# A change to a kernel

A Trainium2 kernel in raw Bass. Each change is traced through the code before it is run; then its result is given, and at the end why.

## The inputs

From the reference program:

~~~python
D_MODEL = 1024
BATCH = 1
SEQ = 256
DEPTH = 2
N_MEM = 256
N_A_LAYERS = DEPTH // 2
N_B_LAYERS = DEPTH - N_A_LAYERS
QBLOCK = 128
TOK_HEADS = 12
HEAD_DIM = 64
MEM_HEADS = 4
MEM_HEAD_DIM = 64
TOK_WIDTH = TOK_HEADS * HEAD_DIM
MEM_WIDTH = MEM_HEADS * MEM_HEAD_DIM
MIX_WIDTH = TOK_WIDTH + MEM_WIDTH
MLA_Q_RANK = 256
MLA_KV_RANK = 128
MLA_NOPE = 64
MLA_ROPE = 32
MLA_V = HEAD_DIM
ROPE_THETA = 10000.0
MLA_IN = MLA_Q_RANK + MLA_KV_RANK + MLA_ROPE + MEM_WIDTH
NSA_GROUPS = 2
NSA_HPG = TOK_HEADS // NSA_GROUPS
NSA_BRANCHES = 3
CMP_LEN = 32
CMP_STRIDE = 16
CMP_HIDDEN = 256
SEL_LEN = 64
SEL_TOPK = 16
WINDOW = 512
NSA_IN = TOK_WIDTH + TOK_HEADS * NSA_BRANCHES + MEM_WIDTH
NSA_KV = NSA_BRANCHES * 2 * NSA_GROUPS * HEAD_DIM
D_FF = 2816
DN_ALPHA = (2 * DEPTH) ** 0.25
DN_BETA = (8 * DEPTH) ** -0.25
LN_EPS = 1e-5
RMS_EPS = 1e-6
NEG = -1e30
FORCE_BONUS = 1e4
N_MIXERS = 2
N_A_LAYERS_2 = (DEPTH + N_MIXERS - 1) // N_MIXERS
N_B_LAYERS_2 = DEPTH // N_MIXERS
def setup_inputs(seed=0):
    out = dict(first_inputs(seed))
    for name, value in second_inputs(seed + 1).items():
        if name != "x":
            out[name + "_2"] = value
    return out
def setup_inputs(seed=0):
    import zlib
    import numpy as np
    out = dict(_drawn_inputs(seed))
    spreads = {}
    factors = {'mla_q_norm_g': 8.0,
     'mla_kv_norm_g': 8.0,
     'cmp_pos': 3.388,
     'cmp_b1': 8.0,
     'norm_g_2': 3.07,
     'hg_norm_g_2': 8.0,
     'lru_b_a_2': 50.492,
     'lru_b_x_2': 36.223,
     'final_g_2': 8.694,
     'lru_conv_b_2': 3.328}
    for name, (base, spread) in spreads.items():
        noise = np.random.default_rng([zlib.crc32(name.encode()), seed]).standard_normal(out[name].shape)
        drawn = base * np.exp(spread * noise) if base else spread * noise
        out[name] = __import__('jax').numpy.asarray(drawn.astype(out[name].dtype))
    for name, factor in factors.items():
        out[name] = (out[name] * factor).astype(out[name].dtype)
    return out
~~~

## The kernel

This version passes the check below. Parts that the changes do not touch are left out, as marked.

~~~python
import math
from contextlib import ExitStack
import numpy as np
import concourse.bass as bass
from concourse import mybir
F32 = mybir.dt.float32
U32 = mybir.dt.uint32
BF16 = mybir.dt.bfloat16
R32 = mybir.dt.float32r
ALU = mybir.AluOpType
ACT = mybir.ActivationFunctionType
AXIS = mybir.AxisListType
P = 128
T = 256
DM = 1024
KC = DM // P
TT = T // P
DEPTH = 2
D_FF = 2816
FT = D_FF // P
HEADS, HD = 12, 64
# ... lines 22 to 30 left out
PEER_HEADS, NKEYS, TOPK = 8, 128, 16
# ... lines 32 to 35 left out
PIECE = 2048
SLOTS = 6
HALF = PIECE // 2
TILE_SLOTS = 6
Q_TILES = 2 * PEER_HEADS
U_TILES = Q_TILES
V_TILES = Q_TILES + NKEYS
LAYER_TILES = Q_TILES + 2 * NKEYS
N_TILES = DEPTH * LAYER_TILES
AHEAD = 3
GROUP = 4
# ... lines 47 to 53 left out
def piece_base(name):
    at = 0
# ... lines 56 to 61 left out
def columns(parts):
    at, where = 0, {}
# ... lines 64 to 67 left out
PARAMS, N_PARAMS = columns(
# ... lines 69 to 71 left out
CONSTS, N_CONSTS = columns([("identity", P), ("mean", P), ("iota", P), ("ones", P), ("eps", 2)])
ATTN, N_ATTN = columns(
# ... lines 74 to 98 left out
def build(nc, stream, tiles_in, keys_in, ada_in, c_in, xT_in, params_in, consts_in, attn_in, masks_in, out):
    ctx = ExitStack()
    with ctx:
# ... lines 102 to 104 left out
        def S(name):
            if name not in semaphores:
                semaphores[name] = ctx.enter_context(nc.semaphore(name))
            return semaphores[name]
        ring = sb("ring", [P, SLOTS, PIECE])
        ring_at = nc.sbuf_base - 4 * SLOTS * PIECE
        ring_low = nc.alloc_sbuf_tensor_at("ring_low", [P, SLOTS, PIECE], F32,
                                           offset=nc.sbuf_base - 4 * SLOTS * PIECE)
        arena = sb("arena", [P, NKEYS * T])
        arena_at = nc.sbuf_base - 4 * NKEYS * T
        xT = sb("xT", [P, KC, T])
# ... lines 116 to 127 left out
        identity = consts[:, CONSTS["identity"]:CONSTS["identity"] + P]
# ... lines 129 to 133 left out
        def param(name, i):
            at = PARAMS[name] + i
            return params[:, at:at + 1]
        def carve(at, *shape, memory=arena):
            n = math.prod(shape)
            view = memory[:, at:at + n]
            if len(shape) == 2:
                return view.rearrange("p (a b) -> p a b", b=shape[1])
            if len(shape) == 3:
                return view.rearrange("p (a b c) -> p a b c", b=shape[1], c=shape[2])
            assert len(shape) == 1
            return view
        class Place:
            def __init__(self, at, end, memory=arena):
                self.at, self.end, self.memory = at, end, memory
            def take(self, *shape):
                at = self.at
                self.at += math.prod(shape)
                assert self.at <= self.end, (self.at, self.end)
                return carve(at, *shape, memory=self.memory)
        LATE = NKEYS * T - 2 * KC * T
        z = carve(LATE, KC, T)
        squares = carve(LATE + KC * T, KC, T)
        std = squares[:, 0, :]
        rstd = squares[:, 1, :]
        n_parts = 4 * HALF + 2 * KC * T + 8 * T
        rounded = nc.alloc_sbuf_tensor_at("rounded", [P, n_parts], F32, offset=arena_at + 4 * NKEYS // 2 * T)
        parts = Place(0, n_parts, rounded)
        w_high = parts.take(4, HALF)
# ... lines 163 to 166 left out
        n_dense = AHEAD * HALF + 8 * T
        dense_at = TILE_SLOTS * HALF
        dense = Place(0, n_dense, nc.alloc_sbuf_tensor_at("dense", [P, n_dense], F32, offset=ring_at + 4 * dense_at))
        tile_high = dense.take(AHEAD, HALF)
        gate_rows_at = dense_at + dense.at
        expert_high = dense.take(4, T)
        expert_low = dense.take(4, T)
        ring_words = ring[:, :, :].rearrange("p s w -> p (s w)")
        rows = Place(gate_rows_at, SLOTS * PIECE, ring_words)
        first_rows = rows.take(2, GROUP, NKEYS)
        second_rows = rows.take(2, GROUP, NKEYS)
        late_act = rows.take(2, T)
        a = Place(0, LATE)
        attn = a.take(N_ATTN)
        masks = a.take(N_MASKS)
        masks_end = a.at
# ... lines 183 to 187 left out
        phase = a.at
# ... lines 189 to 195 left out
        vh = a.take(TT, HEADS * HD)
# ... lines 197 to 209 left out
        ada = Place(phase, NKEYS // 2 * T)
# ... lines 211 to 213 left out
        b = Place(phase, LATE)
        z2 = b.take(2 * GROUPS, T)
        cmp_in = b.take(2, 16, GROUPS * N_CMP)
        cmp_hid = b.take(2, 2, GROUPS * N_CMP)
        peer_keys = carve(BEFORE * T - 16 * NKEYS, 16, NKEYS)
        def attn_const(name, n):
# ... lines 220 to 225 stand in the diff
        tile_done = S("tile_done")
        def mm(out, lhsT, rhs, start, stop):
            return nc.tensor.matmul(out, lhsT, rhs, start=start, stop=stop, skip_group_check=True)
        def arrive(pe, q, turns=0):
            pe.wait_ge(piece_loaded[q % SLOTS], 16 * (q // SLOTS + 1) + 16 * turns)
# ... lines 231 to 235 left out
        def split_mm(out, q, i, b, k, high, low, start, stop):
            wh = w_high[:, 2 * (i % 2) + b, k * P:(k + 1) * P].bitcast(R32)
            wl = ring_low[:, q % SLOTS, b * HALF + k * P:b * HALF + (k + 1) * P].bitcast(R32)
            xh, xl = high.bitcast(R32), low.bitcast(R32)
            mm(out, wh, xh, start, False)
            mm(out, wh, xl, False, False)
            return mm(out, wl, xh, False, stop)
        def part_base(stage):
            return 2 * FFN_PIECES * stage
        def tile_words(t, memory=ring):
            s = t % TILE_SLOTS
            return memory[:, s // 2, s % 2 * HALF:(s % 2 + 1) * HALF]
        def tile_mm(out, t, k, high, low, start, stop):
            cols = slice(k * P, (k + 1) * P)
            wh = tile_high[:, t % AHEAD, cols].bitcast(R32)
            wl = tile_words(t, ring_low)[:, cols].bitcast(R32)
            xh, xl = high.bitcast(R32), low.bitcast(R32)
            mm(out, wh, xh, start, False)
            mm(out, wh, xl, False, False)
            return mm(out, wl, xh, False, stop)
        def project_pair(q, bank, src, ready=None):
            w = slot(q, 2, KC, P)
            for f in range(2):
                for k in range(KC):
                    if f == 0 and ready is not None:
                        ready(k)
                    last = mm(bank[:, f * T:(f + 1) * T], w[:, f, k, :], src[:, k, :], k == 0, k == KC - 1)
# ... lines 263 to 265 left out
        def _(sp):
            def load(q, s):
                sp.dma_start(ring[:, s, :], stream[q]).then_inc(piece_loaded[s], 16)
            sp.dma_start(xT[:, :, :], xT_in).then_inc(S("x_loaded"), 16)
# ... lines 270 to 282 left out
            def load_tile(t, turns=0):
                sp.dma_start(tile_words(t), tiles_in[t + TILE_SLOTS * turns])\
                    .then_inc(tile_loaded[t % TILE_SLOTS], 16)
            def experts(l):
                t0 = LAYER_TILES * l
                end = PIECES_BEFORE[l]
                for t in range(t0, t0 + TILE_SLOTS):
# ... lines 290 to 295 left out
                loops = (LAYER_TILES - TILE_SLOTS) // TILE_SLOTS
                with sp.Fori(0, loops) as i:
                    for s in range(TILE_SLOTS):
                        t = t0 + TILE_SLOTS + s
                        sp.wait_ge(tile_done, i * TILE_SLOTS + (t - TILE_SLOTS + 1))
                        load_tile(t, i)
                for t in range(t0 + (loops + 1) * TILE_SLOTS, t0 + LAYER_TILES):
                    sp.wait_ge(tile_done, t - TILE_SLOTS + 1)
                    load_tile(t)
            experts(0)
            sp.wait_ge(tile_done, LAYER_TILES)
# ... lines 307 to 319 left out
        def unit(kind, h, tt):
            half = HD * (h % 2)
            u = dict(head=h, tt=tt, half=half, kind=kind, gate=None)
            cols = slice(tt * P, (tt + 1) * P)
            if kind == "mla":
                w = P * (tt + 1)
                u.update(w=w, q=qh[0:96, h, cols], k=kh[0:96, h, 0:w], bias=("future", NEG),
                         v=[vh[:, s, h * HD:(h + 1) * HD] for s in range(tt + 1)])
            elif kind == "mem":
                r = slice(half, half + HD)
                u.update(w=T, q=q_mem[r, h // 2, cols], k=k_mem[r, h // 2, :], bias=None,
                         v=[v_mem[:, s, h * HD:(h + 1) * HD] for s in range(TT)])
            else:
                g, r = h // HPG, slice(half, half + HD)
                branch = ("cmp", "sel", "win").index(kind)
                u.update(q=qh[r, h // 2, cols], gate=gate_t[:, tt, 3 * h + branch:3 * h + branch + 1])
# ... lines 336 to 338 left out
                else:
                    w = P * (tt + 1)
                    base = g * HD + (GROUPS * HD if kind == "win" else 0)
                    u.update(w=w, k=(ksel if kind == "sel" else kwin)[r, g, 0:w],
                             bias=("distance", slope),
                             v=[vsw[:, s, base:base + HD] for s in range(tt + 1)])
# ... lines 345 to 402 left out
        pr.at = BEFORE * T
# ... lines 404 to 418 left out
        def _(pe):
# ... lines 420 to 433 left out
            def ffn(m):
                q0 = piece_base(f"ffn{m}")
                t0 = FT * m
# ... lines 437 to 449 left out
                def last_down(i, n, tile):
# ... lines 451 to 453 left out
                    for d in range(KC):
# ... lines 455 to 460 left out
                        if d % 2 == 1:
                            last.then_inc(*((S("bank_summed"), 1) if d < KC - 1 else (piece_done, 1)))
# ... lines 463 to 511 left out
            def attend(m):
                us, u0 = UNITS[m], UNIT_BASE[m]
                for n in range(len(us) + 4):
                    if n < len(us):
# ... lines 516 to 521 left out
                        mm(B[n % 2][:, 0:u["w"]], u["q"], u["k"], True, True).then_inc(S("scores_filled"), 1)
# ... lines 523 to 550 left out
            def mla_projections():
                q0 = piece_base("mla_in")
                for i in range(3):
                    arrive(pe, q0 + i)
                    project_pair(q0 + i, B[i], xT, normed(0) if i == 0 else None).then_inc(piece_done, 1)
# ... lines 556 to 558 left out
                mm(B[3][:, T:2 * T], mean_mat, c_sq[:, 2, :], True, True).then_inc(S("latent_sums"), 1)
# ... lines 560 to 563 left out
                for i in range(6):
                    bank = B[i % 4]
# ... lines 566 to 594 left out
            def shared_keys():
                q0 = piece_base("nsa_kv")
                for i in range(4):
                    arrive(pe, q0 + i)
                    project_pair(q0 + i, B[i], xT, normed(2) if i == 0 else None).then_inc(piece_done, 1)
# ... lines 600 to 628 left out
            def nsa_projections():
                q0 = piece_base("nsa_in")
                for i in range(4):
                    arrive(pe, q0 + i)
                    project_pair(q0 + i, B[i], xT, normed(3) if i == 0 else None).then_inc(piece_done, 1)
# ... lines 634 to 640 left out
            def hgrn():
# ... lines 642 to 647 left out
                for li in range(8):
                    i = li % 4
                    arrive(pe, q0 + 12 + li)
                    if li < 4:
                        w = slot(q0 + 12 + i, KC, T)
                        for s in range(TT):
                            for k in range(KC):
                                last = mm(Y[i][:, s * T:(s + 1) * T], hT[:, k, s * P:(s + 1) * P], w[:, k, :],
                                          k == 0, k == KC - 1)
                    else:
                        pe.wait_ge(S("hg_values"), i + 1)
                        last = project_pair(q0 + 12 + li, Y[i], hT)
# ... lines 660 to 664 left out
                    for b4 in range(4):
                        if li >= 1:
                            pe.wait_ge(S("hg_merged"), 4 * (li - 1) + b4 + 1)
                        for j in range(4):
                            last = mm(B[b4][:, j * P:(j + 1) * P], kk[:, 4 * b4 + j, :], qq[:, 4 * b4 + j, :],
# ... lines 670 to 672 left out
                for b4 in range(4):
                    pe.wait_ge(S("hg_gates"), b4 + 1)
                    for j in range(4):
                        hc = 4 * b4 + j
                        other = hc + 1 - 2 * (hc % 2)
                        last = mm(Y[b4][:, j * P:(j + 1) * P], hg_ek[0][:, hc, :], hg_eq[0][:, other, :],
# ... lines 679 to 681 left out
                for b4 in range(4):
                    pe.wait_ge(S("hg_far"), b4 + 1)
                    for j in range(4):
# ... lines 685 to 687 left out
                        mm(dst, hg_v[:, c, h * P:(h + 1) * P], hg_near[:, hc, :], True, False)
                        last = mm(dst, hg_v[:, 1 - c, h * P:(h + 1) * P], hg_far[:, 2 * h + 1 - c, :],
                                  False, True)
                    last.then_inc(S("hg_o_filled"), 1)
                for b4 in range(4):
                    pe.wait_ge(S("hg_o_squares"), b4 + 1)
                    last = mm(Y[b4][:, :], mean_mat, hg_far[:, 4 * b4:4 * b4 + 4, :].rearrange("p a t -> p (a t)"),
# ... lines 695 to 697 left out
                for i in range(4):
                    arrive(pe, q0 + i)
                    for f in range(2):
                        for k in range(KC):
                            if i == 0 and f == 0:
                                pe.wait_ge(S("hg_out_ready"), k + 1)
                            last = mm(Y[i][:, f * T:(f + 1) * T], slot(q0 + i, 2, KC, P)[:, f, k, :],
                                      hT[:, k, :], k == 0, k == KC - 1)
                    last.then_inc(piece_done, 1)
            def lru():
# ... lines 708 to 715 left out
                for i in range(4):
                    arrive(pe, q0 + i)
                    w = slot(q0 + i, 8, 2, P)
                    for f in range(8):
                        n = 4 * i + f // 2
                        bank = B[n % 4]
                        if f % 2 == 0:
                            pe.wait_ge(S("lru_taken"), 8 if n < 4 else 2 * (n - 3) + 8)
                        for k in range(2):
                            last = mm(bank[:, f % 2 * T:(f % 2 + 1) * T], w[:, f, k, :],
# ... lines 726 to 730 left out
                for i in range(4):
                    arrive(pe, q0 + i)
                    project_pair(q0 + i, Y[i], lru_out,
                                 (lambda k: pe.wait_ge(S("lru_mixed"), k // 2 + 1)) if i == 0 else None)\
                        .then_inc(piece_done, 1)
            def peer(l):
                t0 = LAYER_TILES * l
                u0, v0 = t0 + U_TILES, t0 + V_TILES
                e0 = NKEYS * l
                g0 = N_GROUPS * l
                def scores(h):
# ... lines 742 to 746 left out
                    for j in range(4):
                        tt, hp = j // 2, 2 * h + j % 2
                        last = mm(Y[h % 4][:, j * P:(j + 1) * P], peer_qT[:, hp, tt * P:(tt + 1) * P],
                                  peer_keys[:, hp, :], True, True)
                    last.then_inc(S("peer_s_filled"), 1)
                def project(t, out, turns=0, first=False):
                    pe.wait_ge(S("tile_low"), t + 1 + 12 * turns)
                    for k in range(KC):
                        if first and k % 2 == 0:
                            pe.wait_ge(S("source_ready"), 4 * (4 + l) + k // 2 + 1)
                        last = tile_mm(out, t, k, expert_src_high[:, k, :], expert_src_low[:, k, :],
                                       k == 0, k == KC - 1)
                    last.then_inc(tile_done, 1)
# ... lines 760 to 763 left out
                def gates(j, turns=0):
                    pe.wait_ge(S("rows_ready"), g0 + j + 1 + 12 * turns)
                    if j >= 4:
                        pe.wait_ge(S("gates_stored"), g0 + j - 3 + 12 * turns)
                    for b in range(GROUP):
                        last = mm(Y[j % 4][:, b * NKEYS:(b + 1) * NKEYS], second_rows[:, j % 2, b, :],
                                  first_rows[:, j % 2, b, :], True, True)
                    last.then_inc(S("gates_filled"), 1)
# ... lines 772 to 784 stand in the diff
                    for f in range(2):
                        project(t0 + 2 * h + f, B[h % 4][:, f * T:(f + 1) * T], first=h == 0 and f == 0)
                    if h >= 1:
                        scores(h - 1)
                scores(7)
                for n in range(4):
# ... lines 791 to 794 left out
                for n in range(52, BEFORE):
                    up(n)
                    if n == BEFORE - 3:
                        pe.wait_ge(S("choices_ready"), l + 1)
                        for j in range(3):
                            for tt in range(TT):
                                last = nc.tensor.transpose(Y[j][:, tt * P:(tt + 1) * P], chosen[j][:, tt, :],
                                                           identity)
# ... lines 803 to 809 left out
                        up(BEFORE + 4 + j, i)
                pe.wait_ge(S("gates_stored"), g0 + N_GROUPS)
                for n in range(4):
                    down(n, first=n == 0)
                with pe.Fori(0, 10) as i:
                    for n in range(12):
# ... lines 816 to 821 stand in the diff
            mla_projections()
            mem_kv(0, lambda i: pe.wait_ge(S("heads_s"), 13 + i))
            attend(0)
            mixer_out(0)
            norm_sums(1)
            ffn(1)
# ... lines 828 to 850 left out
        def _(act):
            def run(out, in_, func, **kw):
                return nc.scalar.activation(out, in_, func, **kw)
            def norm_roots(i):
                for b in range(4):
                    sl = slice(2 * b, 2 * b + 2)
# ... lines 857 to 859 left out
                    else:
                        act.wait_ge(*((S("input_ready"), KC * 5 + 2 * b + 2) if i == 6 else
                                      (S("x_ready"), KC * (i - 7) + 2 * b + 2)))
                        run(squares[:, sl, :], xT[:, sl, :], ACT.Square).then_inc(S("squares_ready"), 1)
# ... lines 864 to 866 left out
            def source_high(stage, src, ready, src_high=src_high):
                for b in range(4):
                    if ready is not None:
                        act.wait_ge(S("input_ready"), KC * ready + 2 * b + 2)
                    sl = slice(2 * b, 2 * b + 2)
                    run(src_high[:, sl, :].bitcast(R32), src[:, sl, :], ACT.Copy).then_inc(S("source_high"), 1)
            def weight_high(q, i, b, turns=0):
                if b == 0:
                    arrive(act, q, turns)
                run(w_high[:, 2 * (i % 2) + b, :].bitcast(R32), ring[:, q % SLOTS, b * HALF:(b + 1) * HALF],
                    ACT.Copy).then_inc(S("high_ready"), 1)
            def ffn(m):
                q0 = piece_base(f"ffn{m}")
                def ada_sum(i, turns):
# ... lines 881 to 883 left out
                    run(prod, prod, ACT.Copy, accum_out=mod[:, bass.ds(tile, 1)]).then_inc(S("ada_summed"), 1)
# ... lines 885 to 895 left out
                if m == 0:
                    source_high(m, xT, None)
                for i in range(2):
                    for b in range(2):
                        weight_high(q0 + i, i, b)
                    if i == 0 and m > 0:
                        source_high(m, xT, (None, 1, 2, 4)[m])
# ... lines 903 to 912 left out
            def mem_evac(m):
                q0 = piece_base(f"mem{m}")
                act.wait_ge(piece_done, q0 + 1)
                run(k_mem[:, :, :], B[0][:, :], ACT.Copy).then_inc(S("mem_ready"), 1)
                act.wait_ge(piece_done, q0 + 3)
                run(v_mem[:, :, :], B[1][:, :], ACT.Copy).then_inc(S("mem_ready"), 1)
            def attend(m):
# ... lines 920 to 922 left out
                for n in range(last + 5):
# ... lines 924 to 930 left out
                    if 3 <= n < last + 3:
# ... lines 932 to 934 left out
                        run(probsT[:, j % 3, 0:w], B[2 + j % 2][:, 0:w], ACT.Copy)\
                            .then_inc(S("probsT_ready"), 1)
                    if n >= 5 and us[n - 5]["closes"]:
                        act.wait_ge(S("head_done"), u0 + n - 4)
                        run(oT[:, pair, :], Y[pair % 4][:, 0:T], ACT.Copy).then_inc(S("mix_ready"), 1)
                        pair += 1
                assert pair == PAIRS
            def mla():
                q0 = piece_base("mla_in")
                act.wait_ge(piece_done, q0 + 3)
                run(q_mem[:, :, :], B[2][:, :], ACT.Copy, scale=HD ** -0.5).then_inc(S("q_mem_ready"), 1)
# ... lines 946 to 965 left out
            def shared():
                q0 = piece_base("nsa_kv")
                for i, dst in ((2, ksel), (3, kwin)):
                    act.wait_ge(piece_done, q0 + i + 1)
                    run(dst[:, :, :], B[i][:, :], ACT.Copy).then_inc(S("shared_s"), 1)
                act.wait_ge(piece_done, q0 + 5)
                run(vsw[:, :, :], Y[0][:, :], ACT.Copy).then_inc(S("shared_s"), 1)
# ... lines 973 to 978 left out
                run(kcmp[:, :, :], Y[1][:, 0:GROUPS * N_CMP], ACT.Copy).then_inc(S("shared_s"), 1)
                act.wait_ge(S("vcmp_cleared"), 1)
                run(vcmp[0:N_CMP, :, :], Y[2][0:N_CMP, 0:GROUPS * HD], ACT.Copy).then_inc(S("shared_s"), 1)
            def nsa():
                q0 = piece_base("nsa_in")
                for i in range(4):
                    act.wait_ge(piece_done, q0 + i + 1)
                    dst = qh[:, 2 * i:2 * i + 2, :] if i < 3 else q_mem[:, :, :]
                    run(dst, B[i][:, :], ACT.Copy, scale=HD ** -0.5).then_inc(S("nsa_q_ready"), 1)
# ... lines 988 to 991 left out
            def hgrn():
# ... lines 993 to 1014 left out
                for li in range(8):
                    i = li % 4
                    act.wait_ge(piece_done, q0 + 13 + li)
                    if li < 4:
                        run(hg_v[:, :, i * T:(i + 1) * T], Y[i][:, :].rearrange("p (s v) -> p s v", s=2), ACT.Copy)\
                            .then_inc(S("hg_values"), 1)
                    else:
                        run(hg_g[:, 2 * i:2 * i + 2, :], Y[i][:, :], ACT.Silu).then_inc(S("hg_gates"), 1)
# ... lines 1023 to 1030 left out
                for b4 in range(4):
                    act.wait_ge(S("hg_level"), 33 + b4)
                    run(hg_far[:, 4 * b4:4 * b4 + 4, :], Y[b4][:, :], ACT.Copy).then_inc(S("hg_far"), 1)
# ... lines 1034 to 1039 left out
                for b4 in range(4):
                    act.wait_ge(S("hg_o_sums"), b4 + 1)
                    run(hg_std[:, 4 * b4:4 * b4 + 4, :], Y[b4][:, :], ACT.Sqrt, bias=eps[:, 1:2],
                        scale=float(DM / P)).then_inc(S("hg_o_std"), 1)
            def lru():
# ... lines 1045 to 1049 left out
                for i in range(8):
                    act.wait_ge(piece_done, q0 + i + 1)
                    b4 = i % 4
                    if i < 4:
                        run(conv_in[:, 2 * b4:2 * b4 + 2, CONV_LEFT:CONV_LEFT + T], B[b4][:, :], ACT.Copy)\
# ... lines 1055 to 1094 left out
            def peer(l):
                t0 = LAYER_TILES * l
                u0, v0 = t0 + U_TILES, t0 + V_TILES
                e0 = NKEYS * l
                g0 = N_GROUPS * l
                def high(t, turns=0):
                    act.wait_ge(tile_loaded[t % TILE_SLOTS], 16 * (t // TILE_SLOTS + 1) + 32 * turns)
                    run(tile_high[:, t % AHEAD, :].bitcast(R32), tile_words(t), ACT.Copy)\
                        .then_inc(S("tile_high"), 1)
                def done(t, turns=0):
                    act.wait_ge(tile_done, t + 1 + 12 * turns)
                def take_scores(h):
                    act.wait_ge(S("peer_s_filled"), 8 * l + h + 1)
                    run(peer_s[:, :, 2 * h:2 * h + 2, :],
                        Y[h % 4][:, :].rearrange("p (tt a k) -> p tt a k", tt=TT, k=NKEYS), ACT.Copy)\
                        .then_inc(S("peer_s_ready"), 1)
                def early(n, turns=0):
# ... lines 1112 to 1115 left out
                    high(t + AHEAD, turns)
                def late(j):
# ... lines 1118 to 1121 left out
                    run(slots[:, n:NKEYS, GROUP * j:known],
                        Y[j % 4][:, :].rearrange("p (b i) -> p i b", b=GROUP)[:, n:NKEYS, :], ACT.Copy)\
# ... lines 1124 to 1127 left out
                    last = run(late_act[:, j % 2, 0:known], B[n % 3][:, 0:known], ACT.Gelu_apprx_tanh)
                    if known < T:
                        last = run(slots[:, n, known:T], B[n % 3][:, known:T], ACT.Gelu_apprx_tanh)
                    last.then_inc(S("expert_gelu"), 1)
                    high(t + AHEAD)
                def hidden_high(n, turns=0):
# ... lines 1134 to 1139 stand in the diff
                    if n + 4 < NKEYS:
                        hidden_high(n + 4, turns)
                act.wait_ge(piece_done, PIECES_BEFORE[l])
                source_high(4 + l, hT, 7 + 2 * l, expert_src_high)
                for t in range(t0, t0 + AHEAD):
                    high(t)
                for h in range(8):
                    for f in range(2):
                        t = t0 + 2 * h + f
                        done(t)
                        if f == 1:
                            run(peer_qT[:, 2 * h:2 * h + 2, :], B[h % 4][:, :], ACT.Copy)\
                                .then_inc(S("peer_q_ready"), 1)
                        high(t + AHEAD)
# ... lines 1154 to 1159 left out
                for n in range(48, BEFORE):
# ... lines 1161 to 1164 left out
                    if n == BEFORE - 3:
                        for j in range(3):
                            act.wait_ge(S("choices_turned"), 3 * l + j + 1)
                            run(keyed[:, j, :], Y[j][:, 0:T], ACT.Copy).then_inc(S("keyed_ready"), 1)
                for j in range(N_GROUPS):
                    late(j)
                for n in range(4):
                    hidden_high(n)
                act.wait_ge(S("late_weighed"), g0 + N_GROUPS)
                with act.Fori(0, 10) as i:
                    for n in range(12):
# ... lines 1176 to 1181 stand in the diff
                act.dma_start(dst, src).then_inc(S("loaded"), 16)
            ffn(0)
            act.wait_ge(S("loaded"), 16 * 4)
            norm_roots(0)
            mla()
# ... lines 1187 to 1212 left out
        def _(dve):
# ... lines 1214 to 1217 left out
            def norm(i, ready):
                for b in range(4):
                    sl = slice(2 * b, 2 * b + 2)
                    dve.wait_ge(*ready[b])
                    V.scalar_tensor_tensor(z[:, sl, :], xT[:, sl, :], ALPHA,
                                           Y[b][:, :].rearrange("p (a t) -> p a t", t=T), ALU.mult, ALU.add)\
                        .then_inc(S("z_ready"), 1)
                dve.wait_ge(S("mean_ready"), i + 1)
                for b in range(4):
                    sl = slice(2 * b, 2 * b + 2)
# ... lines 1228 to 1232 left out
                first = chain.n
                for b in range(4):
                    sl = slice(2 * b, 2 * b + 2)
                    chain.add(V.tensor_tensor(z[:, sl, :], z[:, sl, :], wide(rstd, 2), ALU.mult))
                for k in range(KC):
                    chain.wait(first + k // 2 + 1)
                    V.tensor_scalar(xT[:, k, :], z[:, k, :], param("ln_g", KC * i + k),
                                    param("ln_b", KC * i + k), ALU.mult, ALU.add)\
                        .then_inc(S("input_ready"), 1)
            def norm_rms(i):
# ... lines 1243 to 1245 left out
                first = chain.n
                for b in range(4):
                    sl = slice(2 * b, 2 * b + 2)
                    chain.add(V.tensor_tensor(z[:, sl, :], xT[:, sl, :], wide(rstd, 2), ALU.mult))
                for k in range(KC):
                    chain.wait(first + k // 2 + 1)
                    if i < 10:
                        l, n = (i - 6) // 2, (i - 6) % 2
                        shift = 48 * l + 24 * n + k
                        V.tensor_scalar(hT[:, k, :], z[:, k, :], gain[:, i - 6, k:k + 1],
                                        mod[:, shift:shift + 1], ALU.mult, ALU.add)\
                            .then_inc(S("input_ready"), 1)
# ... lines 1258 to 1270 stand in the diff
                for b in range(4):
                    dve.wait_ge(S("source_high"), 4 * stage + b + 1)
                    sl = slice(2 * b, 2 * b + 2)
                    V.tensor_tensor(src_low[:, sl, :].bitcast(R32), src[:, sl, :], src_high[:, sl, :],
                                    ALU.subtract).then_inc(S("source_ready"), 1)
            def weight_low(stage, q, i, b, turns=0, loop=6):
                cols = slice(b * HALF, (b + 1) * HALF)
                dve.wait_ge(S("high_ready"), part_base(stage) + 2 * i + b + 1 + 2 * loop * turns)
                V.tensor_tensor(ring_low[:, q % SLOTS, cols].bitcast(R32), ring[:, q % SLOTS, cols],
                                w_high[:, 2 * (i % 2) + b, :], ALU.subtract).then_inc(S("low_ready"), 1)
            def hidden_parts(n4, n, full, high, ready):
                dve.wait_ge(S(full), n + 1)
                V.tensor_copy(hid_high[:, n4, :].bitcast(R32), hidden[:, n4, :]).then_inc(S(high), 1)
                dve.wait_ge(S(high), n + 1)
                V.tensor_tensor(hid_low[:, n4, :].bitcast(R32), hidden[:, n4, :], hid_high[:, n4, :],
                                ALU.subtract).then_inc(S(ready), 1)
            def ffn(m):
# ... lines 1288 to 1300 left out
                if m == 0:
                    source_low(m, xT)
                for i in range(2):
                    for b in range(2):
                        weight_low(m, q0 + i, i, b)
                    if i == 0 and m > 0:
                        source_low(m, xT)
# ... lines 1308 to 1314 left out
            def mla():
                q0 = piece_base("mla_in")
                r = slice(HD, HD + ROPE)
                sw = slice(HD + ROPE, P)
# ... lines 1319 to 1338 left out
                for i in range(6):
                    bank = B[i % 4][:, :].rearrange("p (a t) -> p a t", t=T)
                    dve.wait_ge(S("heads_s"), i + 1)
                    dve.wait_ge(*((S("heads_v"), i) if i else (S("rope_key_ready"), 1)))
                    chain.add(V.tensor_tensor(rope_t[r, 0:2, :], bank[sw, :, :], wide(sin, 2), ALU.mult))
                    chain.add(V.tensor_tensor(rope_t[r, 2:4, :], bank[r, :, :], wide(cos, 2), ALU.mult))
# ... lines 1345 to 1376 left out
            def shared():
                q0 = piece_base("nsa_kv")
                for j in range(2):
                    dve.wait_ge(piece_done, q0 + j + 1)
                    bank = B[j][:, :].rearrange("p (a t) -> p a t", t=T)
                    g = slice(2 * j, 2 * j + 2)
                    chain.add(V.tensor_copy(z2[0:HD, g, :], bank[0:HD, :, :]))
                    chain.add(V.tensor_copy(z2[HD:P, g, 0:T - 1], bank[HD:P, :, 1:T]))
# ... lines 1385 to 1393 left out
            def nsa():
                chain.add(V.memset(probs_c[:, :, :], 0.0))
                dve.wait_ge(S("gates_raw"), 2)
                for s in range(TT):
                    g = gate_t[:, s, 0:3 * HEADS:3]
                    at = ATTN["cmp_valid"] + s
                    last = V.tensor_scalar(g, g, attn[:, at:at + 1], None, ALU.mult)
                last.then_inc(S("gates_ready"), 1)
            def adaptive():
# ... lines 1403 to 1416 left out
                for n in range(4):
                    at = 24 * n + KC
# ... lines 1419 to 1513 left out
            def lru():
# ... lines 1515 to 1535 left out
                first = chain.n
                for j in range(CONV_W):
                    for k in range(KC):
# ... lines 1539 to 1544 left out
                        chain.wait(first + KC * (j - 1) + k + 1)
# ... lines 1546 to 1574 left out
            class Lows:
                def __init__(self, t):
                    self.t, self.owed = t, 0.0
                def low(self, t, turns=0):
                    dve.wait_ge(S("tile_high"), t + 1 + 12 * turns)
# ... lines 1580 to 1600 left out
            def peer(l):
                t0 = LAYER_TILES * l
                u0, v0 = t0 + U_TILES, t0 + V_TILES
                e0 = NKEYS * l
                g0 = N_GROUPS * l
                lows = Lows(t0)
                source_low(4 + l, hT, expert_src_high, expert_src_low)
                lows.until(t0 + 6)
                for h in range(8):
# ... lines 1610 to 1613 left out
                    for tt in range(TT):
                        s1 = peer_top[:, tt, 2 * h, :].unsqueeze(2).to_broadcast([P, TOPK, TOPK])
                        s2 = peer_top[:, tt, 2 * h + 1, :].unsqueeze(1).to_broadcast([P, TOPK, TOPK])
                        chain.add(V.tensor_tensor(cand[:, tt, h, :].rearrange("p (a b) -> p a b", b=TOPK),
                                                  s1, s2, ALU.add))
                    chain.wait()
                    top16(lambda tt: cand[:, tt, h, :],
                          lambda tt: cand2[:, tt, h, :],
                          lambda tt: best[:, tt, h, :], lambda tt: best_pos[:, tt, h, :], TT, lows)
                for tt in range(TT):
                    m = best[:, tt, :, 0:1].to_broadcast([P, 8, TOPK])
                    chain.add(V.tensor_tensor(cand[:, tt, :, 0:TOPK], best[:, tt, :, :], m, ALU.subtract))
# ... lines 1626 to 1636 left out
                for j in range(2):
                    for tt in range(TT):
                        place = best_abf[j][:, tt, :, :].unsqueeze(3).to_broadcast([P, 8, TOPK, TOPK])
                        steps = iota[:, 0:TOPK].unsqueeze(1).unsqueeze(1).to_broadcast([P, 8, TOPK, TOPK])
                        keys = peer_idf[:, tt, :, :].rearrange("p (h two) k -> p h two k", two=2)[:, :, j, :]
# ... lines 1642 to 1649 left out
                        chain.add(V.tensor_reduce(chosen[j][:, tt, :].rearrange("p (h k) -> p h k", k=TOPK),
# ... lines 1651 to 1658 left out
                for tt in range(TT):
                    last = V.tensor_tensor(chosen[2][:, tt, :].rearrange("p (h k) -> p h k", k=TOPK),
                                           best[:, tt, :, :],
                                           gsum[:, tt, :].unsqueeze(2).to_broadcast([P, 8, TOPK]), ALU.mult)
# ... lines 1663 to 1667 left out
                def gate_rows(j):
                    if j >= 2:
                        dve.wait_ge(S("gates_filled"), g0 + j - 1)
                    t = slice(GROUP * j, GROUP * (j + 1))
                    V.tensor_tensor(second_rows[:, j % 2, :, :], wide(iota, GROUP),
                                    keyed[:, 1, t].unsqueeze(2).to_broadcast([P, GROUP, NKEYS]), ALU.is_equal)
                    for b in range(GROUP):
                        at = GROUP * j + b
                        last = V.tensor_scalar(first_rows[:, j % 2, b, :], iota, keyed[:, 0, at:at + 1],
                                               keyed[:, 2, at:at + 1], ALU.is_equal, ALU.mult)
                    last.then_inc(S("rows_ready"), 1)
                def weigh(j):
                    n = BEFORE + j
                    t = slice(GROUP * j, GROUP * (j + 1))
                    dve.wait_ge(S("expert_gelu"), e0 + n)
                    dve.wait_ge(S("gates_filled"), g0 + j + 1)
                    V.tensor_tensor(slots[:, 0:n, t], slots[:, 0:n, t],
                                    Y[j % 4][:, :].rearrange("p (b i) -> p i b", b=GROUP)[:, 0:n, :], ALU.mult)\
# ... lines 1686 to 1693 left out
                def hidden_low(n, turns=0):
                    dve.wait_ge(S("expert_high"), e0 + n + 1 + 12 * turns)
                    V.tensor_tensor(expert_low[:, n % 4, :].bitcast(R32), slots[:, n + 12 * turns, :],
                                    expert_high[:, n % 4, :], ALU.subtract).then_inc(S("expert_hidden"), 1)
                def down(n, turns=0):
                    if n + 2 < NKEYS:
                        lows.low(v0 + n + 2, turns)
                    if n + 4 < NKEYS:
# ... lines 1702 to 1711 left out
                late_weigh(N_GROUPS - 1)
                for n in range(4):
                    hidden_low(n)
                with dve.Fori(0, 10) as i:
                    for n in range(12):
# ... lines 1717 to 1728 stand in the diff
            dve.wait_ge(S("loaded"), 16 * 4)
            norm(0, end("ffn0", FFN_PIECES, 0))
            mla()
            attend(0)
            norm(1, steps("out0"))
# ... lines 1734 to 1741 left out
            ffn(3)
            norm(5, end("ffn3", FFN_PIECES, 3))
            adaptive()
            norm_rms(6)
            hgrn()
# ... lines 1747 to 1759 stand in the diff
            def load(m, i, b, turns=0):
                pool.dma_start(ada_w[:, b, :], ada_in[ADA_PER_STAGE * m + i + 2 * turns])\
                    .then_inc(S(f"ada_loaded{b}"), 16)
            def tile(m, i, more, turns=0):
                count = ADA_PER_STAGE * m + i + 2 * turns
# ... lines 1765 to 1793 left out
def constants():
    consts = np.zeros((P, N_CONSTS), np.float32)
    consts[:, CONSTS["identity"]:CONSTS["identity"] + P] = np.eye(P)
# ... lines 1797 to 1806 left out
    for name, scale in (("rope_k", 1.0), ("rope_q", (HD + ROPE) ** -0.5)):
        at = ATTN[name]
        attn[HD:HD + ROPE, at:at + T] = np.concatenate([cos, cos]) * scale
        attn[HD + ROPE:P, at:at + T] = np.concatenate([-sin, sin]) * scale
# ... lines 1811 to 1825 left out
def tiles(w):
    rows, cols = w.shape
    return w.reshape(rows // P, P, cols // P, P).transpose(2, 1, 0, 3)
# ... lines 1829 to 1839 left out
def lay_out(i):
# ... lines 1841 to 1906 left out
    def cols(a):
# ... lines 1908 to 1939 left out
~~~

## The check

Each version is built for the chip and then run in the instruction-level simulator with its race detector on. The run must end, and the outputs must be finite and agree with the reference within bounds. A version can fail by a data race, a semaphore race, a deadlock, NaN or inf, wrong values, a read of memory that it has not written, or a refusal by the build. The simulator fills memory that was never written with NaN and refuses most reads of bytes that still belong to an earlier tile.

## Change 1, to the kernel above

~~~diff
--- before.py
+++ after.py
@@ -220,6 +220,8 @@
             return attn[:, ATTN[name]:ATTN[name] + n]
         Y = [ctx.enter_context(nc.psum_tensor(f"gather{i}", [P, 512], F32)) for i in range(4)]
         B = [ctx.enter_context(nc.psum_tensor(f"turn{i}", [P, 512], F32)) for i in range(4)]
+        sum_banks = [B[1], B[0], B[2], B[3]]
+        row_sums = carve(LATE, 4, HALF // 2)
         piece_loaded = [S(f"piece_loaded{i}") for i in range(SLOTS)]
         piece_done = S("piece_done")
         tile_loaded = [S(f"tile_loaded{i}") for i in range(TILE_SLOTS)]
@@ -772,13 +774,32 @@
                 def down(n, turns=0, first=False, final=False):
                     pe.wait_ge(S("tile_low"), v0 + n + 1 + 12 * turns)
                     pe.wait_ge(S("expert_hidden"), e0 + n + 1 + 12 * turns)
-                    for d in range(KC):
-                        last = tile_mm(Y[d // 2][:, d % 2 * T:(d % 2 + 1) * T], v0 + n, d,
-                                       expert_high[:, n % 4, :], expert_low[:, n % 4, :],
-                                       first and d % 2 == 0, final)
-                        if final and d % 2 == 1 and d < KC - 1:
-                            last.then_inc(S("bank_summed"), 1)
+                    t = v0 + n
+                    for tt in range(TT):
+                        hh = expert_high[:, n % 4, tt * P:(tt + 1) * P].bitcast(R32)
+                        hl = expert_low[:, n % 4, tt * P:(tt + 1) * P].bitcast(R32)
+                        for b in range(2):
+                            cols = slice(b * HALF // 2, (b + 1) * HALF // 2)
+                            bank = Y[2 * tt + b][:, :]
+                            vh = tile_high[:, t % AHEAD, cols].bitcast(R32)
+                            vl = tile_words(t, ring_low)[:, cols].bitcast(R32)
+                            mm(bank, hh, vh, first, False)
+                            mm(bank, hh, vl, False, False)
+                            last = mm(bank, hl, vh, False, final)
+                            if final and 2 * tt + b < 3:
+                                last.then_inc(S("rows_summed"), 1)
                     last.then_inc(tile_done, 1)
+                def turn_sums():
+                    for tt in range(TT):
+                        for b in range(2):
+                            pe.wait_ge(S(("sums_moved_s", "sums_moved_v")[b]), 2 * l + tt + 1)
+                            for k in range(4 * b, 4 * b + 4):
+                                at = k % 2 * T + tt * P
+                                last = nc.tensor.transpose(sum_banks[k // 2][:, at:at + P],
+                                                           row_sums[:, 2 * tt + b, k % 4 * P:(k % 4 + 1) * P],
+                                                           identity)
+                                if tt == TT - 1 and k % 2 == 1:
+                                    last.then_inc(S("sums_turned"), 1)
                 for h in range(8):
                     if h >= 4:
                         pe.wait_ge(S("peer_q_ready"), 8 * l + h - 3)
@@ -816,6 +837,7 @@
                         down(4 + n, i)
                 for n in range(NKEYS - 4, NKEYS):
                     down(n, final=n == NKEYS - 1)
+                turn_sums()
             ffn(0)
             pe.wait_ge(S("loaded"), 16 * 4)
             norm_sums(0)
@@ -1134,6 +1156,8 @@
                     run(expert_high[:, n % 4, :].bitcast(R32), slots[:, n + 12 * turns, :], ACT.Copy)\
                         .then_inc(S("expert_high"), 1)
                 def down(n, turns=0):
+                    if n + AHEAD >= NKEYS:
+                        return
                     done(v0 + n, turns)
                     if n + AHEAD < NKEYS:
                         high(v0 + n + AHEAD, turns)
@@ -1176,6 +1200,9 @@
                         down(n, i)
                 for n in range(120, NKEYS):
                     down(n)
+                for tt in range(TT):
+                    act.wait_ge(S("rows_summed"), 3 * l + 2 * tt + 1)
+                    run(row_sums[:, 2 * tt, :], Y[2 * tt][:, :], ACT.Copy).then_inc(S("sums_moved_s"), 1)
             act.wait_ge(S("x_loaded"), 16)
             for dst, src in ((params[:, :], params_in), (consts[:, :], consts_in),
                              (attn[:, :], attn_in), (masks[:, :], masks_in)):
@@ -1258,13 +1285,13 @@
                     else:
                         V.tensor_scalar(hT[:, k, :], z[:, k, :], param("final_g", k), None, ALU.mult)\
                             .then_inc(S("output_ready"), 1)
-            def residual(r, ready):
+            def residual(r, ready, banks=Y):
                 l, n = r // 2, r % 2
                 for k in range(KC):
                     if k % 2 == 0:
                         dve.wait_ge(*ready[k // 2])
                     at = 48 * l + 24 * n + 16 + k
-                    V.scalar_tensor_tensor(xT[:, k, :], Y[k // 2][:, k % 2 * T:(k % 2 + 1) * T],
+                    V.scalar_tensor_tensor(xT[:, k, :], banks[k // 2][:, k % 2 * T:(k % 2 + 1) * T],
                                            mod[:, at:at + 1], xT[:, k, :], ALU.mult, ALU.add)\
                         .then_inc(S("x_ready"), 1)
             def source_low(stage, src, src_high=src_high, src_low=src_low):
@@ -1717,12 +1744,14 @@
                         down(n, i)
                 for n in range(120, NKEYS):
                     down(n)
+                for tt in range(TT):
+                    dve.wait_ge(*((S("rows_summed"), 3 * l + 2) if tt == 0 else (tile_done, t0 + LAYER_TILES)))
+                    V.tensor_copy(row_sums[:, 2 * tt + 1, :], Y[2 * tt + 1][:, :]).then_inc(S("sums_moved_v"), 1)
             def end(name, n, stage):
                 return ([(S("bank_summed"), 3 * stage + b + 1) for b in range(3)]
                         + [(piece_done, piece_base(name) + n)])
             def summed(l):
-                return ([(S("bank_summed"), 3 * (4 + l) + b + 1) for b in range(3)]
-                        + [(tile_done, LAYER_TILES * (l + 1))])
+                return [(S("sums_turned"), 4 * l + b + 1) for b in range(4)]
             def steps(name):
                 return [(piece_done, piece_base(name) + b + 1) for b in range(4)]
             ffn(0)
@@ -1747,13 +1776,13 @@
             residual(0, steps("hg_out"))
             norm_rms(7)
             peer(0)
-            residual(1, summed(0))
+            residual(1, summed(0), sum_banks)
             norm_rms(8)
             lru()
             residual(2, steps("lru_out"))
             norm_rms(9)
             peer(1)
-            residual(3, summed(1))
+            residual(3, summed(1), sum_banks)
             norm_rms(10)
         @block.gpsimd
         def _(pool):
~~~

### Trace

1. The hunks, in diff order:
   - Setup: `sum_banks = [B[1], B[0], B[2], B[3]]`, and `row_sums`, 4x512 words at `LATE` in the arena.
   - PE `down`: operands exchanged. Tokens are now the output rows, 512 columns per matmul, over banks Y[0..3]. `rows_summed` replaces the peer's `bank_summed`.
   - PE `turn_sums`: transposes from `row_sums` into B, with `sums_moved_s/v` and `sums_turned`.
   - PE: a `turn_sums()` call after the last `down`.
   - ACT `down`: early return for the last three n.
   - ACT: copies Y[0] and Y[2] into `row_sums`.
   - DVE `residual`: takes `banks`.
   - DVE: copies Y[1] and Y[3]; `summed` waits on `sums_turned`.
   - Two calls pass `sum_banks`.

2. Does the exchanged product have the right shape and value? The old stationary operand was a [128 experts, 128 outputs] slice and the moving one was `expert_high` [128, 256]. Now `hh` is `expert_high[:, n % 4, tt*128:(tt+1)*128]`, and `vh` is columns 0..511 or 512..1023 of the 1024-word tile. A matmul gives `lhsT.T @ rhs`, so bank Y[2*tt+b] holds tokens tt*128.. by model columns b*512... The three terms are high*high, high*low and low*high, the same set as before. Each output is 512 fp32 = 2048 bytes, one bank, and the moving operand has 512 elements, the stated maximum. The R32 operands are the same rounded bytes as before. The values hold.

3. Are the accumulation flags right? At n=0 each of the four banks gets `start=first=True` once, on its first matmul, and that matmul covers every column and all four quadrants. The Trainium skill's page on PSUM says a first matmul clears bits over the whole bank; here no second group shares the bank, so nothing is lost. Trips n=1..127 pass False and add. At n=127 `final` stops only the third matmul.

4. Who used Y before n=0? The gate banks are read by ACT and DVE. PE waits `gates_stored` for `g0 + N_GROUPS`, then `expert_hidden >= e0+1`. DVE issues `hidden_low(0)` after `late_weigh(N_GROUPS - 1)`. Y[0] is then rewritten first, and all of those reads lie behind that chain.

5. Slot reuse in the loop: a middle trip, turns=5, n=6 in the Fori, calls `down(4 + n, i)`, expert 4+6+60=70. Twelve is a multiple of `AHEAD`=3, `TILE_SLOTS`=6 and 4, so the static slot indices agree. `tile_done` rides on the last of twelve matmuls (Y[3], low*high), and the PE completes matmuls in program order. A new tile load or new high part therefore follows all reads. One increment per tile remains, so thresholds do not shift.

6. ACT early return: `if n + AHEAD >= NKEYS` fires for n=125,126,127 in the static tail. Inside the Fori, n is static and small, so it never fires there. For n=125 the skipped `high` would be expert 128, and the skipped `hidden_high(129)` was already excluded. At n=124, `high(v0+127)` is still issued; `hidden_high(127)` came at n=123. Only three `done` waits disappear. ACT's next instruction waits `rows_summed >= 3*l+1`, which fires within the n=127 matmuls, later than tiles 125 and 126 complete. No overwrite is exposed.

7. Counts of `rows_summed`, layer 0: Y[0] gives 1, Y[1] gives 2, Y[2] gives 3, Y[3] gives none but `tile_done` reaches t0+280... `LAYER_TILES` is 16+256=272, so it reaches 272. ACT waits 1 then 3; DVE waits 2 then `tile_done` 272. Layer 1: 4 and 6 on ACT, 5 and 544 on DVE. Only PE increments, in order. Each reader takes a finished bank while PE writes a later one: ACT on Y[0] beside PE on Y[1] are different banks. DVE Y[1] beside ACT Y[2] also differ. No bank conflict.

8. Does `row_sums` overwrite live `slots`? `LATE` = 32768-4096 = 28672 words, slot row 112. The 2048 words cover rows 112..119, the bytes of `z`. The last readers are ACT `hidden_high(119)` and DVE `hidden_low(119)`. The n=127 matmuls waited `expert_hidden` at e0+128, which lies behind every high and low, and both copies lie behind n=127. `rounded` ends at word 16384+10240=26624, below it.

9. `turn_sums`: tt=0, b=0 waits `sums_moved_s >= 2l+1`, and k=0..3 read row 0. tt=0, b=1 waits `sums_moved_v >= 2l+1` and reads row 1 for k=4..7. tt=1 uses 2l+2 and rows 2 and 3. Every row read is written: rows 0 and 2 by ACT, rows 1 and 3 by DVE. The output for k lands at `sum_banks[k//2]`, column k%2*256+tt*128, which is the [model, token] layout that `residual` reads. Input, identity and PSUM output are fp32. Transposes touch disjoint columns, and a cleared written bit leaves data intact.

10. Earlier users of B: late gelus read B[n%3] on ACT, before `expert_gelu`, before the weighing and before all down work. B[3] served the query projections, whose ACT copy came earlier still. The first transpose follows `sums_moved_s`, later than those in ACT's order. Closed.

11. `sums_turned` increments for tt=1 at k=1,3,5,7: 4 per layer, matching `4*l+b+1`. DVE reads B[1] after 1 while PE writes B[0], another bank. `residual` follows DVE's own Y[3] copy, which PE needs, so no cycle forms. The dropped `bank_summed` was used at stages 4 and 5; the ffn stages 0..3 come before and keep their values.

12. Can the following norm's statistics matmul overwrite a bank that `residual` still reads? ACT squares follow `x_ready` 2b+2, so the first square follows the read of `sum_banks[0]` = B[1], while B[0], B[2] and B[3] may still be unread. The bank `norm_sums` writes is in left-out lines. If it is B[1], the order of `sum_banks` closes this exactly; nothing printed shows another bank. `z` is rewritten only after DVE has finished `residual`, which waited for the eighth final transpose. `squares` lies past `row_sums`, on rows 120..127, whose readers are finished. The lru projections wait for normalised input, after all residual reads.

13. Weighing these: flags, counts, layout and lifetimes all agree. The riskiest new access is the DVE read of B banks beside the next norm's matmul, closed by `sum_banks = [B[1], B[0], ...]` together with the `x_ready` wait, subject to the unseen bank. The forecast is a pass.

Verdict before the run: it passes the check (chance of passing: 86 in 100).

### Result

The version passed the check. It also gave the right result on a Trainium2 chip.

## Why change 1 passed

A near version deadlocked:

~~~text
DeadlockException: Deadlock detected!
simulate(): machine quiescent with 29 timeline(s) still parked — deadlock:
  core 0 I-13408: parked on SemWait { wait: SyncWait { sync_type: semaphore, id: 174, ant_name: Some("rows_summed"), wait_mode: sem_ge_imm, wait_value: Some(1), wait_reg: None }, receive_overhead_ns: 8 }
  core 0 I-18489: parked on SemWait { wait: SyncWait { sync_type: semaphore, id: 204, ant_name: Some("tile_high"), wait_mode: sem_ge_imm, wait_value: Some(272), wait_reg: None }, receive_overhead_ns: 7 }
[cut]
~~~

From that version to this one:

~~~diff
--- before.py
+++ after.py
@@ -1157,5 +1157,5 @@
                         .then_inc(S("expert_high"), 1)
                 def down(n, turns=0):
-                    if n + 4 >= NKEYS:
+                    if n + AHEAD >= NKEYS:
                         return
                     done(v0 + n, turns)
~~~

The easiest break was ACT's early return. ACT's `down(n)` waits with `done(v0 + n, turns)` and then issues `high(v0 + n + AHEAD, turns)`, which also feeds later tiles. With `AHEAD` = 3 and `NKEYS` = 128, the last such call is at n = 124, for expert 127. `if n + AHEAD >= NKEYS:` returns first at n = 125, so that call stands and only calls with nothing left to produce are skipped.

The near version returned at `n + 4 >= NKEYS`, that is from n = 124. In layer 0, `v0` is 16 + 128 = 144, so the lost tile is 271, whose high part is the 272nd `tile_high` increment. The message shows a wait for `tile_high` 272; the printed wait of that form is `dve.wait_ge(S("tile_high"), t + 1 + 12 * turns)` with t = 271. Without the low part, PE's last `down` cannot pass its `tile_low` wait, so `rows_summed` stays below 1. ACT has moved on to `act.wait_ge(S("rows_summed"), 3 * l + 1)`, the other wait in the message, and never makes the missing high part.

The rule comes from the code: a return may skip only trips whose remaining increments nobody waits for. The message confirms the break.

The trace in hindsight. Step 6 decided it: it found that `high(v0+127)` is still issued at n = 124, and that `hidden_high(127)` came at n = 123. Those recount correctly. Step 7 first says "`tile_done` reaches t0+280", but the true value is t0+272, which the same step then gives; its thresholds 1, 3, 2 and 272, then 4, 6, 5 and 544 are right. 

Steps 4 and 10 rest partly on left-out lines about earlier users of Y and B. Step 12 rests on the unprinted bank of the norm sums, and infers it from the order of `sum_banks`. The pass leaves no race reported there, and the chip result was right, but neither shows which bank it is.

To carry over. When a guard makes an engine leave the last trips of a software-pipelined loop early, compute the last trip that still produces something for a later trip, using the look-ahead of each producer in the body (here `AHEAD` = 3 beside 4).
